# A change to a kernel

A Trainium2 kernel in Tile for eight cores. Each change is traced through the code before it is run; then its result is given, and at the end why.

## The inputs

From the reference program:

~~~python
D_MODEL = 2048
BATCH = 1
SEQ = 512
DEPTH = 1
D_MIX = D_MODEL
ATT_WIDTH = D_MIX // 2
ATT_HEADS = 16
ATT_HEAD_DIM = ATT_WIDTH // ATT_HEADS
DILATED_PATTERNS = ((128, 1), (512, 4), (2048, 16))
GLA_WIDTH = D_MIX - ATT_WIDTH
GLA_HEADS = 4
GLA_KEY_WIDTH = GLA_WIDTH // 2
GLA_DK = GLA_KEY_WIDTH // GLA_HEADS
GLA_DV = GLA_WIDTH // GLA_HEADS
GLA_GATE_RANK = 16
GLA_GATE_NORM = 16.0
GLA_CHUNK = 64
REL_BUCKETS = 32
REL_MAX_DIST = 1024
EPS = 1e-6
NEG_INF = -1e30
PROJ_SIZES = (ATT_WIDTH, ATT_WIDTH, ATT_WIDTH, ATT_WIDTH,
              GLA_KEY_WIDTH, GLA_KEY_WIDTH, GLA_WIDTH, GLA_WIDTH,
              GLA_GATE_RANK, GLA_GATE_RANK)
PROJ_COLS = int(sum(PROJ_SIZES))
PROJ_SPLITS = [int(s) for s in np.cumsum(PROJ_SIZES)[:-1]]
kernel_name = "hybrid_dilated_attn_gla_block"
_drawn_inputs = setup_float32
def setup_float32(seed: int = 0) -> dict:
    key = jax.random.key(0)
    ks = jax.random.split(key, 14)
    f32 = jnp.float32
    x = jax.random.normal(ks[0], (BATCH, SEQ, D_MODEL), f32)
    c = jax.random.normal(ks[1], (BATCH, D_MODEL), f32)
    w_cond = jax.random.normal(ks[2], (DEPTH, D_MODEL, 3 * D_MODEL), f32) * (0.5 * D_MODEL ** -0.5)
    b_cond = jax.random.normal(ks[3], (DEPTH, 3 * D_MODEL), f32) * 0.02
    w_in = jax.random.normal(ks[4], (DEPTH, D_MODEL, PROJ_COLS), f32) * (D_MODEL ** -0.5)
    gla_gate_up_fwd = jax.random.normal(ks[5], (DEPTH, GLA_GATE_RANK, GLA_KEY_WIDTH), f32) * (GLA_GATE_RANK ** -0.5)
    gla_gate_bias_fwd = jax.random.normal(ks[6], (DEPTH, GLA_KEY_WIDTH), f32) * 0.01
    gla_gate_up_bwd = jax.random.normal(ks[7], (DEPTH, GLA_GATE_RANK, GLA_KEY_WIDTH), f32) * (GLA_GATE_RANK ** -0.5)
    gla_gate_bias_bwd = jax.random.normal(ks[8], (DEPTH, GLA_KEY_WIDTH), f32) * 0.01
    gla_norm_gain = 1.0 + 0.02 * jax.random.normal(ks[9], (DEPTH, GLA_WIDTH), f32)
    rel_bias = jax.random.normal(ks[10], (REL_BUCKETS, ATT_HEADS), f32) * 0.5
    w_out = jax.random.normal(ks[11], (DEPTH, D_MIX, D_MODEL), f32) * (D_MIX ** -0.5)
    final_gain = 1.0 + 0.02 * jax.random.normal(ks[12], (D_MODEL,), f32)
    return {"x": x, "c": c, "w_cond": w_cond, "b_cond": b_cond, "w_in": w_in,
            "gla_gate_up_fwd": gla_gate_up_fwd, "gla_gate_bias_fwd": gla_gate_bias_fwd,
            "gla_gate_up_bwd": gla_gate_up_bwd, "gla_gate_bias_bwd": gla_gate_bias_bwd,
            "gla_norm_gain": gla_norm_gain, "rel_bias": rel_bias, "w_out": w_out,
            "final_gain": final_gain}
def setup_float32(seed=0):
    import zlib
    import numpy as np
    out = dict(_drawn_inputs(seed))
    spreads = {}
    factors = {'b_cond': 3.817,
     'gla_gate_up_fwd': 3.991,
     'gla_gate_bias_fwd': 49.709,
     'gla_gate_up_bwd': 3.325,
     'gla_gate_bias_bwd': 42.043,
     'gla_norm_gain': 29.018,
     'rel_bias': 5.499,
     'final_gain': 8.358}
    for name, (base, spread) in spreads.items():
        noise = np.random.default_rng([zlib.crc32(name.encode()), seed]).standard_normal(out[name].shape)
        drawn = base * np.exp(spread * noise) if base else spread * noise
        out[name] = __import__('jax').numpy.asarray(drawn.astype(out[name].dtype))
    for name, factor in factors.items():
        out[name] = (out[name] * factor).astype(out[name].dtype)
    return out
def setup_inputs():
    return {k: jnp.asarray(v).astype(jnp.bfloat16) for k, v in setup_float32(0).items()}
~~~

## The kernel

This version passes the check below.

~~~python
import numpy as np
import ml_dtypes
from concourse import mybir
import concourse.bass as bass
from concourse.libnrt import PhysicalAddress, get_dma_mask_from_physical, logical_to_physical_core_id
BF = mybir.dt.bfloat16
F32 = mybir.dt.float32
U16 = mybir.dt.uint16
ACT = mybir.ActivationFunctionType
ALU = mybir.AluOpType
GROUP = [list(range(8))]
EPS = 1e-6
def input_shard_spec():
    return {}
def _bucket(rel):
    n = np.abs(rel)
    large = 8 + (np.log(np.maximum(n, 1) / 8) / np.log(1024 / 8) * 8).astype(np.int32)
    large = np.minimum(large, 15)
    return np.where(rel > 0, 16, 0) + np.where(n < 8, n, large)
def _constants():
    delta = np.arange(1024) - 511
    bucket = _bucket(delta)
    onehot = np.zeros((32, 1024), np.float32)
    onehot[bucket, np.arange(1024)] = 1.0
    count = (np.abs(delta) <= 64).astype(np.int32)
    count += (delta % 4 == 0) & (np.abs(delta) <= 256)
    count += delta % 16 == 0
    logc = np.where(count > 0, np.log(np.maximum(count, 1)), -1e30).astype(np.float32)
    j = np.arange(128)[:, None]
    i = np.arange(128)[None, :]
    bf = ml_dtypes.bfloat16
    tri = np.stack([np.eye(128), np.eye(128)[::-1], j <= i, j >= i, (j - i) % 64 == 0], axis=1).astype(bf)
    return onehot.astype(bf), np.stack([logc, logc]), tri
def kernel(tc, ins, outs):
    nc = tc.nc
    onehot_d, logc_d, tri_d = [nc.inline_tensor(a, name=n) for a, n in zip(_constants(), ("onehot", "logc", "tri"))]
    fdram = nc.dram_tensor("fdram", [2, 1024], F32)
    x = ins["x"][0]
    wc = ins["w_cond"][0].rearrange("(p j) n -> p j n", j=16)
    wi = ins["w_in"][0].rearrange("(k p) n -> p k n", p=128)
    wo_d = ins["w_out"][0].rearrange("(k p) n -> p k n", p=128)
    out = outs[0][0]
    pid = nc.sync.partition_id()
    pidg = nc.gpsimd.partition_id()
    nc.scalar.preload_act_table_set("natural_log_exp_and_others")
    def after(a, b, kind=mybir.DependencyClass.Sync):
        tc.add_manual_dep(a.ins, b.ins.name, mybir.DependencyInfo(kind, mybir.DependencyReason.DATA), reason="pace")
    def order(a, b):
        after(a, b, mybir.DependencyClass.NoSync)
    with tc.sbuf_pool(name="sb", bufs=1) as sb, tc.psum_pool(name="ps", bufs=2) as ps:
        def T(shape, dt, name, bufs=1, tag=None):
            return sb.tile(shape, dt, name=name, bufs=bufs, tag=tag or name)
        def acc(shape, name):
            return ps.tile(shape, F32, name=name, tag="acc", bufs=4)
        def sps(shape, name):
            return ps.tile(shape, F32, name=name, tag="s", bufs=2)
        def trp(shape, name):
            return ps.tile(shape, BF, name=name, tag="tr", bufs=2)
        xab = [T([128, 2, 8, 2, 2, 64], BF, f"xab{i}", tag=f"xab{i}") for i in range(2)]
        mod = T([128, 8, 4], F32, "mod")
        wlrg = T([128, 8, 64], BF, "wlrg")
        ssg = T([128, 4], F32, "ssg")
        gvt = T([128, 4, 128], BF, "gvt")
        ggt = T([128, 4, 128], BF, "ggt")
        aall = [T([128, 8, 128], BF, f"aall{b}") for b in range(4)]
        zall = [T([128, 8, 130], F32, f"zall{b}") for b in range(4)]
        x1 = T([128, 1024], BF, "x1")
        nc.sync.dma_start(out=x1[:], in_=x[bass.ds(pid * 64, 64), :].rearrange("t (h f) -> h t f", h=2))
        tri = T([128, 5, 128], BF, "tri")
        nc.scalar.dma_start(out=tri[:], in_=tri_d[:, :, :])
        ident, flip = tri[:, 0, :], tri[:, 1, :]
        cT = T([128, 16], BF, "cT")
        nc.scalar.dma_start(out=cT[:], in_=ins["c"][0].rearrange("(p j) -> p j", j=16))
        onehot = T([32, 1024], BF, "onehot")
        nc.scalar.dma_start(out=onehot[:], in_=onehot_d[:, :])
        wlr = T([128, 64], BF, "wlr")
        wT1 = T([128, 16, 256], BF, "wT1")
        wlrp = T([128, 16, 128], BF, "wlrp")
        nc.gpsimd.memset(wlrp[:], 0.0)
        wcs = T([128, 16, 512], BF, "wcs", tag="big")
        for js in (slice(0, 4), slice(4, 8), slice(8, 12), slice(12, 14), slice(14, 16)):
            for lo, off in ((256, 0), (0, 2048)):
                nc.sync.dma_start(out=wcs[:, js, lo:lo + 256], in_=wc[:, js, bass.ds(pid * 256 + off, 256)])
        brow = T([1, 2, 256], BF, "brow")
        nc.gpsimd.dma_start(out=brow[:], in_=ins["b_cond"][0:1].rearrange("o (t n) -> o t n", t=3)[:, 0:2, bass.ds(pidg * 256, 256)])
        rel = T([32, 2], BF, "rel")
        nc.gpsimd.dma_start(out=rel[:], in_=ins["rel_bias"][:, bass.ds(pidg * 2, 2)])
        logc = []
        for hf in range(2):
            t = T([2, 512], F32, "logc", tag="g", bufs=2)
            nc.gpsimd.dma_start(out=t[:], in_=logc_d[:, hf * 512:(hf + 1) * 512])
            logc.append(t)
        nc.gpsimd.dma_start(out=wlr[:].rearrange("p (j n) -> p j n", j=2), in_=wi[:, bass.ds(pidg * 2, 2), 7168:7200])
        up = T([128, 2, 128], BF, "up")
        nc.vector.memset(up[:], 0.0)
        ones = T([1, 1], BF, "ones")
        nc.vector.memset(ones[:], 1.0)
        one128 = T([128, 128], BF, "one128")
        nc.vector.memset(one128[:], 1.0)
        zero4 = T([128, 4], BF, "zero4")
        nc.vector.memset(zero4[:], 0.0)
        nc.vector.memset(zero4[:, 0:2], 1.0)
        epst = T([128, 1], F32, "epst")
        nc.vector.memset(epst[:], EPS)
        lns = T([128, 1], F32, "lns")
        nc.vector.memset(lns[:], float(np.log(128.0 ** -0.5)))
        nhalf = T([128, 4], F32, "nhalf")
        nc.vector.memset(nhalf[:], -0.5)
        lrT = T([128, 512], BF, "lrT")
        aq = [T([128, 512], BF, f"aq{h}") for h in range(2)]
        lr1 = T([128, 64], BF, "lr1")
        nc.vector.memset(lr1[:], 0.0)
        nc.vector.memset(lr1[32:33, :], 1.0)
        pair = T([128, 128], F32, "pair")
        nc.vector.tensor_copy(pair[:], tri[:, 4, :])
        ce = T([128, 16], F32, "ce")
        nc.scalar.activation(ce[:], cT[:], ACT.Exp, scale=-1.0)
        nc.vector.tensor_scalar_add(ce[:], ce[:], 1.0)
        nc.vector.reciprocal(ce[:], ce[:])
        sc = T([128, 16], BF, "sc")
        nc.vector.tensor_mul(sc[:], ce[:], cT[:])
        sq = T([128, 1024], BF, "sq")
        ssx = T([128, 1], F32, "ssx")
        rx = T([128, 1], F32, "rx")
        nc.scalar.activation(sq[:], x1[:], ACT.Square, accum_out=ssx[:])
        pss = sps([128, 1], "pss")
        nc.tensor.matmul(pss[:], pair[:], ssx[:], start=True, stop=True)
        nc.scalar.activation(rx[:], pss[:], ACT.Ln, bias=epst[:], scale=1.0 / 2048)
        nc.scalar.activation(rx[:], rx[:], ACT.Exp, scale=-0.5)
        xn = T([128, 1024], BF, "xn")
        nc.vector.tensor_scalar(xn[:], x1[:], rx[:], None, ALU.mult)
        xT1 = [T([128, 4, 128], BF, f"xT1{i}") for i in range(2)]
        for i in range(2):
            tp = trp([128, 4, 128], "tp")
            for j in range(4):
                itp = nc.tensor.transpose(tp[:, j, :], xn[:, (4 * i + j) * 128:(4 * i + j + 1) * 128], ident)
            if i == 0:
                nc.vector.tensor_copy(xT1[i][:], tp[:])
            else:
                nc.scalar.copy(xT1[i][:], tp[:])
        gq = T([128, 512], BF, "gq")
        gk = T([128, 512], BF, "gk")
        gall = T([128, 8, 512], BF, "gall")
        shared = [t[:] for t in (*xab, mod, wlrg, lrT, gvt, ggt, gq, gk, ssg, gall, *aall, *zall)]
        with tc.collective(replica_groups=GROUP, shared_outs=shared, sems=22) as cc:
            sems = iter(cc.sems)
            def send(dst, srct):
                sem = next(sems)
                n = cc.remote_dma_broadcast_einops(dst, srct, remote_sem=sem, repeat="R p f -> S p R f")
                return lambda: cc.wait_inc(sem, n, acquire=[dst])
            def chip(arm):
                rank = arm.logical % 8
                return rank, [PhysicalAddress.from_phys(logical_to_physical_core_id(arm.logical - rank + r, 0)) for r in range(8)]
            def to(arm, pa):
                return dict(pid=pa.pnc, routing_id=pa.rid, dma_engine_mask=get_dma_mask_from_physical(arm.pa.phys, pa.phys))
            def arms():
                for arm in tc.SwitchCoreId([mybir.EngineType.Pool], n=128):
                    rank, pas = chip(arm)
                    def put(r, dst, src_, sem):
                        cc.remote_dma(dst, src_, remote_sem=sem, **to(arm, pas[r]))
                        return get_dma_mask_from_physical(arm.pa.phys, pas[r].phys).bit_count()
                    yield rank, pas, put
            def send_root(dst, srct):
                sem = next(sems)
                for rank, pas, put in arms():
                    put(0, dst[:, rank, :], srct, sem)
                    if rank == 0:
                        n = sum(get_dma_mask_from_physical(p.phys, pas[0].phys).bit_count() for p in pas)
                        cc.wait_inc(sem, n, acquire=[dst])
            rwlr = send(wlrg[:], wlr[:])
            def gather_x(i, q, k=None):
                if k is not None:
                    return send(xab[i][:, q, :, k].rearrange("p r b c -> p r (b c)"), xT1[i][:, 2 * q + k, :])
                return send(xab[i][:, q].rearrange("p r a b c -> p r (a b c)"), xT1[i][:, 2 * q:2 * q + 2, :].rearrange("p a b -> p (a b)"))
            rx = [gather_x(0, 0)]
            pm = sps([128, 4], "pm")
            order(nc.tensor.matmul(pm[:], ident, zero4[:], start=True, stop=False, skip_group_check=True), itp)
            bro = [brow[:, 1, 0:128], brow[:, 1, 128:256], brow[:, 0, 0:128], brow[:, 0, 128:256]]
            for n in range(4):
                nc.tensor.matmul(pm[:, n:n + 1], bro[n], ones[:], start=False, stop=False, skip_group_check=True)
            for j in range(16):
                for n in range(4):
                    ipm = nc.tensor.matmul(pm[:, n:n + 1], wcs[:, j, n * 128:(n + 1) * 128], sc[:, j:j + 1],
                                     start=False, stop=(j == 15 and n == 3), skip_group_check=True)
                if j == 7:
                    ipm7 = ipm
            mod1 = T([128, 4], F32, "mod1")
            modi = nc.vector.tensor_copy(mod1[:], pm[:])
            rmod = send(mod[:], mod1[:])
            rx.append(gather_x(0, 1))
            fss = []
            for hf in range(2):
                cols = slice(hf * 512, (hf + 1) * 512)
                pf = sps([2, 512], "pf")
                ipf = nc.tensor.matmul(pf[:], rel[:], onehot[:, cols], start=True, stop=True)
                order(ipf, ipm)
                fs = T([2, 512], F32, "fs", tag="sbt", bufs=2)
                ifs = nc.vector.tensor_add(fs[:], pf[:], logc[hf][:])
                order(ifs, modi)
                fss.append(fs)
                if hf == 0:
                    ifs0 = ifs
            rx.append(gather_x(1, 0))
            after(cc.last_trigger, ifs)
            for hf in range(2):
                order(nc.gpsimd.dma_start(out=fdram[:, hf * 512:(hf + 1) * 512], in_=fss[hf][:]), cc.last_trigger)
            gn = T([128, 1], BF, "gn")
            ign = nc.gpsimd.dma_start(out=gn[:], in_=ins["gla_norm_gain"][0, bass.ds(pidg * 128, 128)].unsqueeze(1))
            order(ign, cc.last_trigger)
            for k in range(2):
                rx.append(gather_x(1, 1, k))
                order(cc.last_trigger, ign)
            hcol = (pidg // 2) * 128
            order(nc.gpsimd.dma_start(out=up[0:16, 0, :], in_=ins["gla_gate_up_fwd"][0, :, bass.ds(hcol, 128)]), cc.last_trigger)
            order(nc.gpsimd.dma_start(out=up[16:32, 1, :], in_=ins["gla_gate_up_bwd"][0, :, bass.ds(hcol, 128)]), cc.last_trigger)
            order(nc.gpsimd.dma_start(out=up[32:33, 0, :], in_=ins["gla_gate_bias_fwd"][0:1, bass.ds(hcol, 128)]), cc.last_trigger)
            iup = nc.gpsimd.dma_start(out=up[32:33, 1, :], in_=ins["gla_gate_bias_bwd"][0:1, bass.ds(hcol, 128)])
            order(iup, cc.last_trigger)
            rwlr()
            rx[0]()
            rmod()
            for r in rx[1:]:
                r()
            def wload(name, off, gate=None):
                w = T([128, 16, 128], BF, name, tag="w", bufs=3)
                i = nc.sync.dma_start(out=w[:], in_=wi[:, :, bass.ds(off, 128)])
                if gate is not None:
                    after(i, gate)
                return w
            wi2 = ins["w_in"][0].rearrange("(h k p) n -> p h k n", p=128, h=2)
            wT1h = wT1[:].rearrange("p (h k) n -> p h k n", h=2)
            for lo, hi, gates in ((0, 2, (ipm7, modi)), (2, 4, (modi, modi)), (4, 8, (ifs0, ifs0))):
                for h in range(2):
                    i = nc.sync.dma_start(out=wT1h[:, h, lo:hi, 0:256], in_=wi2[:, h, lo:hi, bass.ds((pid // 2) * 256 + (pid % 2) * 1024 + 5120, 256)])
                    after(i, gates[h])
            w2 = T([128, 2, 16, 128], BF, "w2", tag="xab1")
            wav, wag = w2[:, 0], w2[:, 1]
            nc.scalar.copy(wlrp[:, :, 0:32], wlrg[:].rearrange("p r (j n) -> p (r j) n", j=2))
            KORDER = [q * 2 + h * 8 + k for q in range(3) for h in range(2) for k in range(2)] + [6, 14, 7, 15]
            hT = T([128, 16, 512], BF, "hT")
            for n, kt in enumerate(KORDER):
                src_ = xab[(kt % 8) // 4][:, (kt % 4) // 2, :, kt % 2, kt // 8, :]
                dst = hT[:, kt, :].rearrange("p (r t) -> p r t", r=8)
                s1, s2 = mod[:, kt // 2, kt % 2:kt % 2 + 1], mod[:, kt // 2, 2 + kt % 2:3 + kt % 2]
                if n in (2, 5, 8, 11):
                    nc.scalar.activation(dst, src_, ACT.Identity, bias=s2, scale=s1)
                else:
                    ihT = nc.vector.tensor_scalar(dst, src_, s1, s2, ALU.mult, ALU.add)
            wt = T([128, 512], BF, "wt")
            nc.vector.memset(wt[:], 0.0)
            for t in aq:
                order(nc.vector.memset(t[:], 0.0), ihT)
            wf = acc([128, 512], "wf")
            for n in range(3):
                iwf = nc.tensor.matmul(wf[:], wt[:, 0:128], wt[:], start=(n == 0), stop=(n == 2))
                order(iwf, ipf)
            pT1 = [acc([128, 256], "pT1") for _ in range(4)]
            plr = sps([128, 64], "plr")
            for n, kt in enumerate(KORDER):
                for b in range(4):
                    iT1 = nc.tensor.matmul(pT1[b][:], hT[:, kt, b * 128:(b + 1) * 128], wT1[:, kt, :], start=(n == 0), stop=(n == 15))
                    if n == 0 and b == 0:
                        order(iT1, iwf)
                    if n == 4 and b == 0:
                        iT4 = iT1
            hown = T([128, 16, 64], BF, "hown")
            hTh, hoh = [t[:].rearrange("p (h k) n -> p h k n", h=2) for t in (hT, hown)]
            for ks in (slice(0, 6), slice(6, 8)):
                order(nc.gpsimd.tensor_copy(hoh[:, :, ks, :], hTh[:, :, ks, bass.ds(pidg * 64, 64)]), iup)
            for n, kt in enumerate(KORDER):
                iplr = nc.tensor.matmul(plr[:], wlrp[:, kt, :], hown[:, kt, :], start=(n == 0), stop=(n == 15))
                if n == 0:
                    order(iplr, iT1)
            iT1 = iplr
            wg1 = T([128, 16, 128], BF, "wg1", tag="w", bufs=3)
            for q in range(2):
                for h in range(2):
                    ks = slice(8 * h + 4 * q, 8 * h + 4 * q + 4)
                    i = nc.sync.dma_start(out=wg1[:, ks, :], in_=wi[:, ks, bass.ds((pid % 2) * 512 + (pid // 2) * 128 + 4096, 128)])
                    after(i, iT4)
            K = tc.keep_in_program_order
            ev = T([128, 2, 4, 128], BF, "ev")
            ilr = K(nc.vector.tensor_copy(lr1[0:32, :], plr[0:32, :]))
            waq = T([128, 16, 128], BF, "waq", tag="w", bufs=3)
            for h, gate in ((0, ihT), (1, ilr)):
                for q in range(2):
                    ks = slice(8 * q + 4 * h, 8 * q + 4 * h + 4)
                    after(nc.sync.dma_start(out=waq[:, ks, :], in_=wi[:, ks, bass.ds(pid * 128, 128)]), gate)
            rlr = send(lrT[:].rearrange("p (r t) -> p r t", r=8), lr1[:])
            rlr()
            for b in range(4):
                iev = K(nc.scalar.copy(ev[:, :, b, :], pT1[b][:, 0:256].rearrange("p (s f) -> p s f", s=2)))
            wak = wload("wak", pid * 128 + 1024, iev)
            sv, sg = next(sems), next(sems)
            for rank, pas, put in arms():
                t, sem = (ggt, sg) if rank % 2 else (gvt, sv)
                for half in range(2):
                    put(rank - rank % 2 + half, t[:], ev[:, half], sem)
            cc.wait_inc(sv, 16, acquire=[gvt[:]])
            cc.wait_inc(sg, 16, acquire=[ggt[:]])
            def part(w, p, lo, hi, cols=slice(0, 512)):
                for n in range(lo, hi):
                    kt = KORDER[n]
                    i = K(nc.tensor.matmul(p[:], w[:, kt, :], hT[:, kt, cols], start=(n == 0), stop=(n == 15)))
                    if n == 0:
                        order(i, iT1)
            pg = sps([128, 512], "pg")
            part(wg1, pg, 0, 8)
            pzs = []
            for d in range(2):
                pz = acc([128, 512], "pz")
                K(nc.tensor.matmul(pz[:], up[:, d, :], lrT[:], start=True, stop=True))
                u = T([128, 512], F32, "u", bufs=2)
                K(nc.scalar.activation(u[:], pz[:], ACT.Abs))
                K(nc.scalar.activation(u[:], u[:], ACT.Exp, scale=-1.0))
                K(nc.scalar.activation(u[:], u[:], ACT.Ln, bias=1.0))
                pzs.append((pz, u))
            part(wg1, pg, 8, 16)
            gqk1 = T([128, 512], BF, "gqk1")
            igqk = K(nc.scalar.copy(gqk1[:], pg[:]))
            sq_sem, sk_sem = next(sems), next(sems)
            for rank, pas, put in arms():
                t, sem = (gk, sk_sem) if rank % 2 else (gq, sq_sem)
                for half in range(2):
                    put(rank - rank % 2 + half, t[:], gqk1[:], sem)
            cc.wait_inc(sq_sem, 16, acquire=[gq[:]])
            cc.wait_inc(sk_sem, 16, acquire=[gk[:]])
            M = T([128, 2, 896], F32, "M", tag="xab0")
            iM = K(nc.gpsimd.dma_start(out=M[:], in_=bass.AP(fdram, 0, [[1, 128], [1024, 2], [1, 896]])))
            after(iM, igqk)
            for t in zall:
                K(nc.gpsimd.memset(t[:], 0.0))
            for h, gate in ((0, iev), (1, igqk)):
                after(nc.sync.dma_start(out=w2[:, 0, 8 * h:8 * h + 8, :], in_=wi[:, 8 * h:8 * h + 8, bass.ds(pid * 128 + 2048, 128)]), gate)
            pq = acc([128, 512], "pq")
            part(waq, pq, 0, 16)
            fac = {}
            for d in range(2):
                pz, u = pzs[d]
                g = T([128, 512], F32, "g", bufs=2)
                K(nc.vector.scalar_tensor_tensor(g[:], pz[:], 0.0, u[:], ALU.min, ALU.subtract))
                cs = T([128, 513], F32, f"cs{d}")
                nc.vector.memset(cs[:, 0:1], 0.0)
                K(nc.vector.tensor_tensor_scan(cs[:, 1:513], g[:], g[:], 0.0, ALU.add, ALU.bypass))
                C = cs[:, 1:513] if d == 0 else cs[:, 0:512]
                m = T([128, 4], F32, f"m{d}")
                K(nc.vector.tensor_copy(m[:], cs[:, 64:512:128]))
                D = T([128, 4, 128], F32, "D", bufs=2)
                K(nc.vector.tensor_tensor(D[:], C.rearrange("p (c i) -> p c i", c=4), m[:].unsqueeze(2).to_broadcast([128, 4, 128]), ALU.subtract))
                sq_ = 1.0 / 16 if d == 0 else -1.0 / 16
                fq = T([128, 512], BF, f"fq{d}")
                fk = T([128, 512], BF, f"fk{d}")
                ifk = K(nc.scalar.activation(fk[:], D[:].rearrange("p c i -> p (c i)"), ACT.Exp, scale=-sq_))
                K(nc.scalar.activation(fq[:], D[:].rearrange("p c i -> p (c i)"), ACT.Exp, scale=sq_, bias=lns[:]))
                dm = T([128, 3], F32, f"dm{d}")
                K(nc.vector.tensor_tensor(dm[:], m[:, 1:4], m[:, 0:3], ALU.subtract))
                f = T([128, 3], F32, f"f{d}")
                ifac = K(nc.scalar.activation(f[:], dm[:], ACT.Exp, scale=1.0 / 16))
                if d == 0:
                    ifac0 = ifk
                fac[d] = (fq, fk, f)
            pqr = pq[:].rearrange("p (b t) -> p b t", b=4)[:, :, ::-1]
            iaq = K(nc.scalar.activation(aq[0][0:64, :].rearrange("p (b t) -> p b t", b=4), pqr[0:64], ACT.Copy, scale=0.125))
            wg = T([128, 16, 256], BF, "wg")
            after(nc.sync.dma_start(out=wg[:], in_=wc[:, :, bass.ds(pid * 256 + 4096, 256)]), ifac0)
            bg = T([128, 2], BF, "bg")
            for n in range(2):
                after(nc.sync.dma_start(out=bg[:, n:n + 1], in_=ins["b_cond"][0, bass.ds(pid * 256 + 4096 + n * 128, 128)].unsqueeze(1)), ifac0)
            pk = sps([128, 512], "pk")
            ak = T([128, 512], BF, "ak")
            wo = T([128, 16, 256], BF, "wo", tag="wT1")
            after(nc.sync.dma_start(out=wo[:, 8:16, :], in_=wo_d[:, 8:16, bass.ds(pid * 256, 256)]), iaq)
            for lo in (0, 8):
                after(nc.sync.dma_start(out=wag[:, lo:lo + 4, :], in_=wi[:, lo:lo + 4, bass.ds(pid * 128 + 3072, 128)]), iaq)
            big2 = T([128, 8192], BF, "big2", tag="big")
            PTall = big2[:, 0:4096].rearrange("p (u k t) -> p u k t", u=8, k=4)
            av = T([128, 4, 128], BF, "av")
            sag = T([128, 512], F32, "sag")
            sgg = T([128, 4, 128], F32, "sgg")
            sps_, dens, rds, PTs, Ps = {}, {}, {}, {}, {}
            def S(u):
                b, h = divmod(u, 2)
                sps_[u] = sps([128, 512], "s")
                K(nc.tensor.matmul(sps_[u][:], aq[h][:, b * 128:(b + 1) * 128], ak[:], start=True, stop=True))
            sbts = {}
            def Xv(u):
                b, h = divmod(u, 2)
                if h == 0:
                    dens[b] = T([128, 2], F32, "den", bufs=4)
                sbt = T([128, 512], F32, "sbt", bufs=2)
                nm = T([128, 1], F32, "nm", bufs=4)
                K(nc.vector.tensor_tensor_reduce(sbt[:], sps_[u][:], M[:, h, 384 - 128 * b:896 - 128 * b], -1.0, 3e38, ALU.add, ALU.min, accum_out=nm[:]))
                sbts[u] = sbt, nm
            def Xa(u):
                b, h = divmod(u, 2)
                sbt, nm = sbts[u]
                Ps[u] = T([128, 512], BF, "P", bufs=2)
                K(nc.scalar.activation(Ps[u][:], sbt[:], ACT.Exp, bias=nm[:], scale=-1.0, accum_out=dens[b][:, h:h + 1]))
            def X(u):
                Xv(u)
                Xa(u)
            def PTr(u, eng):
                b, h = divmod(u, 2)
                ptp = trp([128, 512], "ptp")
                for k in range(4):
                    K(nc.tensor.transpose(ptp[:, k * 128:(k + 1) * 128], Ps[u][:, k * 128:(k + 1) * 128], ident))
                PTs[u] = PTall[:, u]
                dst = PTs[u].rearrange("p a b -> p (a b)")
                K(nc.vector.tensor_copy(dst, ptp[:]) if eng == 0 else nc.scalar.copy(dst, ptp[:]))
                if h == 1:
                    rds[b] = T([128, 2], F32, "rd", bufs=4)
                    K(nc.vector.reciprocal(rds[b][:], dens[b][:]))
            def gate_tanh(p):
                th = T([128, 256], F32, "th", bufs=2)
                K(nc.scalar.activation(th[:], p[:], ACT.Tanh, scale=0.5))
                return th
            def gate_mul(p, th, dst):
                K(nc.vector.scalar_tensor_tensor(dst, th[:], 1.0, p[:], ALU.add, ALU.mult))
            pvs = {}
            def vproj(b, lo=0, hi=16):
                if lo == 0:
                    pvs[b] = acc([128, 128], "pT2")
                p = pvs[b]
                for n in range(lo, hi):
                    kt = KORDER[n]
                    K(nc.tensor.matmul(p[:], hT[:, kt, b * 128:(b + 1) * 128], wav[:, kt, :], start=(n == 0), stop=(n == 15)))
                if hi == 16:
                    K(nc.scalar.activation(av[:, b, :], p[:], ACT.Copy, scale=0.5))
            qts, atts, Ss, st1 = {}, {}, {}, {}
            kts = {}
            def gla_scale():
                for d in range(2):
                    kts[d] = T([128, 512], BF, f"kt{d}")
                    K(nc.vector.tensor_mul(kts[d][:], gk[:], fac[d][1][:]))
                for d in range(2):
                    qts[d] = T([128, 512], BF, f"qt{d}")
                    K(nc.vector.tensor_mul(qts[d][:], gq[:], fac[d][0][:]))
            def gla_kk(d):
                seq = [0, 1, 2] if d == 0 else [3, 2, 1]
                pt = trp([128, 4, 128], "pt")
                for c in seq:
                    K(nc.tensor.transpose(pt[:, c, :], kts[d][:, c * 128:(c + 1) * 128], ident))
                kk = T([128, 4, 128], BF, f"kk{d}")
                lo = min(seq)
                K(nc.scalar.copy(kk[:, lo:lo + 3, :], pt[:, lo:lo + 3, :]))
                st1[d] = (kk, seq)
            def gla_att(d):
                pa = acc([128, 4, 128], "pa")
                for c in range(4):
                    cc_ = slice(c * 128, (c + 1) * 128)
                    K(nc.tensor.matmul(pa[:, c, :], kts[d][:, cc_], qts[d][:, cc_], start=True, stop=True))
                atts[d] = T([128, 4, 128], BF, f"att{d}")
                K(nc.vector.scalar_tensor_tensor(atts[d][:], pa[:], 3e38, tri[:, 2 + d:3 + d, :].to_broadcast([128, 4, 128]), ALU.min, ALU.mult))
            pkvs = {}
            def gla_kv(d):
                kk, seq = st1[d]
                pkvs[d] = acc([128, 4, 128], "pkv")
                for c in seq:
                    K(nc.tensor.matmul(pkvs[d][:, c, :], kk[:, c, :], gvt[:, c, :], start=True, stop=True))
            def gla_states():
                for d in range(2):
                    Ss[d] = T([128, 4, 128], BF, f"S{d}")
                U = [None, None]
                for n in range(3):
                    for d in range(2):
                        (kk, seq), f, pkv = st1[d], fac[d][2], pkvs[d]
                        c = seq[n]
                        fi, tgt = (c, c + 1) if d == 0 else (c - 1, c - 1)
                        if n == 0:
                            Un = T([128, 128], F32, "U", bufs=4)
                            K(nc.vector.tensor_copy(Un[:], pkv[:, c, :]))
                        else:
                            cp = seq[n - 1]
                            fp = cp if d == 0 else cp - 1
                            Un = T([128, 128], F32, "U", bufs=4)
                            K(nc.vector.scalar_tensor_tensor(Un[:], U[d], f[:, fp:fp + 1], pkv[:, c, :], ALU.mult, ALU.add))
                        U[d] = Un[:]
                        K(nc.scalar.activation(Ss[d][:, tgt, :], U[d], ACT.Copy, scale=f[:, fi:fi + 1]))
            gla_scale()
            K(nc.vector.tensor_scalar(aq[1][64:128, :].rearrange("p (b t) -> p b t", b=4), pqr[64:128], 0.125, None, ALU.mult))
            part(wak, pk, 0, 9)
            gla_kk(0)
            gla_kk(1)
            gla_att(0)
            part(wak, pk, 9, 12)
            gla_att(1)
            dmt = T([128, 1], F32, "dmt")
            K(nc.scalar.activation(dmt[:], epst[:], ACT.Tanh))
            thg = T([128, 512], F32, "thg", tag="u", bufs=2)
            K(nc.scalar.activation(thg[:], ggt[:].rearrange("p b f -> p (b f)"), ACT.Tanh, scale=0.5))
            part(wak, pk, 12, 16)
            K(nc.scalar.copy(ak[:], pk[:]))
            gla_kv(0)
            gla_kv(1)
            gla_states()
            def gate_column():
                pgc = acc([128, 2], "pgc")
                K(nc.tensor.matmul(pgc[:], ident, zero4[:, 2:4], start=True, stop=False, skip_group_check=True))
                for j in range(16):
                    for n in range(2):
                        K(nc.tensor.matmul(pgc[:, n:n + 1], wg[:, j, n * 128:(n + 1) * 128], sc[:, j:j + 1],
                                           start=False, stop=(j == 15 and n == 1), skip_group_check=True))
                gc = T([128, 2], F32, "gc")
                K(nc.vector.tensor_tensor(gc[:], pgc[:], bg[:], ALU.add))
                gh = T([128, 4], BF, "gh")
                K(nc.vector.tensor_copy(gh[:, 0:2], gc[:]))
                K(nc.vector.tensor_tensor(gh[:, 2:4], gc[:], gh[:, 0:2], ALU.subtract))
                dg = T([128, 4, 128], BF, "dg")
                K(nc.vector.tensor_tensor(dg[:], tri[:, 0:1, :].to_broadcast([128, 4, 128]), gh[:].unsqueeze(2).to_broadcast([128, 4, 128]), ALU.mult))
                return dg
            def gate_rows(dg):
                pgate = acc([128, 256], "pgate")
                for i in range(2):
                    K(nc.tensor.matmul(pgate[:], one128[:], dg[:, 2 * i:2 * i + 2, :].rearrange("p a f -> p (a f)"), start=(i == 0), stop=(i == 1)))
                K(nc.scalar.copy(gate[:], pgate[:]))
            gate = T([128, 256], F32, "gate")
            def fold(eng, kts):
                for kt in kts:
                    K(eng.tensor_tensor(wo[:, kt, :], wo[:, kt, :], gate[:], ALU.mult))
            vproj(0)
            S(0)
            S(1)
            X(0)
            X(1)
            K(nc.vector.scalar_tensor_tensor(sgg[:].rearrange("p b f -> p (b f)"), thg[:], 1.0, ggt[:].rearrange("p b f -> p (b f)"), ALU.add, ALU.mult))
            vproj(1)
            o_ps = acc([128, 4, 128], "o_ps")
            for c in range(4):
                ops = [(atts[0][:, c, :], gvt[:, c, :]), (atts[1][:, c, :], gvt[:, c, :])]
                if c > 0:
                    ops.append((qts[0][:, c * 128:(c + 1) * 128], Ss[0][:, c, :]))
                if c < 3:
                    ops.append((qts[1][:, c * 128:(c + 1) * 128], Ss[1][:, c, :]))
                for n, (l, r) in enumerate(ops):
                    K(nc.tensor.matmul(o_ps[:, c, :], l, r, start=(n == 0), stop=(n == len(ops) - 1)))
            ssg1 = T([128, 4], F32, "ssg1")
            for c in range(4):
                junk = T([128, 128], BF, "junk", bufs=2)
                ijunk = K(nc.scalar.activation(junk[:], o_ps[:, c, :], ACT.Square, accum_out=ssg1[:, c:c + 1]))
            ss_sem = next(sems)
            for rank, pas, put in arms():
                put(rank ^ 1, ssg[:], ssg1[:], ss_sem)
            cc.wait_inc(ss_sem, 16, acquire=[ssg[:]])
            after(nc.sync.dma_start(out=wo[:, 0:8, :], in_=wo_d[:, 0:8, bass.ds(pid * 256, 256)]), ijunk)
            for lo in (4, 12):
                after(nc.sync.dma_start(out=wag[:, lo:lo + 4, :], in_=wi[:, lo:lo + 4, bass.ds(pid * 128 + 3072, 128)]), ijunk)
            xs = T([128, 4, 256], BF, "xs")
            after(nc.sync.dma_start(out=xs[:], in_=x.rearrange("(b p) d -> p b d", p=128)[:, :, bass.ds(pid * 256, 256)]), ijunk)
            fg = T([128, 256], BF, "fg")
            after(nc.sync.dma_start(out=fg[:], in_=ins["final_gain"][bass.ds(pid * 256, 256)].unsqueeze(0).to_broadcast([128, 256])), ijunk)
            S(2)
            X(2)
            dg = gate_column()
            PTr(0, 0)
            vproj(2)
            S(3)
            PTr(1, 0)
            gate_rows(dg)
            X(3)
            vg = T([128, 4], F32, "vg")
            K(nc.vector.tensor_tensor(vg[:], ssg[:], ssg1[:], ALU.add))
            K(nc.vector.tensor_scalar(vg[:], vg[:], 4.0 / 256, 4.0 * EPS, ALU.mult, ALU.add))
            rg = T([128, 4], F32, "rg")
            K(nc.gpsimd.tensor_tensor(rg[:], vg[:], nhalf[:], ALU.pow))
            fold(nc.gpsimd, range(8, 14))
            S(4)
            PTr(2, 1)
            X(4)
            vproj(3)
            S(5)
            PTr(3, 0)
            pag = [acc([128, 256], "pag") for _ in range(2)]
            part(wag, pag[0], 0, 6, slice(0, 256))
            gf = T([128, 4, 128], BF, "gf")
            for c in range(4):
                K(nc.vector.scalar_tensor_tensor(gf[:, c, :], o_ps[:, c, :], rg[:, c:c + 1], sgg[:, c, :], ALU.mult, ALU.mult))
            X(5)
            S(6)
            PTr(4, 1)
            part(wag, pag[0], 6, 8, slice(0, 256))
            ptg = trp([128, 512], "ptg")
            for c in range(4):
                K(nc.tensor.transpose(ptg[:, c * 128:(c + 1) * 128], gf[:, c, :], ident))
            gT = T([128, 512], BF, "gT")
            K(nc.vector.tensor_scalar(gT[:], ptg[:], gn[:], None, ALU.mult))
            wgall = send(gall[:], gT[:])
            K(cc.last_trigger)
            wgall()
            fold(nc.gpsimd, [14, 15, 0, 1, 2, 3])
            X(6)
            part(wag, pag[0], 8, 10, slice(0, 256))
            S(7)
            part(wag, pag[0], 10, 13, slice(0, 256))
            PTr(5, 0)
            part(wag, pag[0], 13, 16, slice(0, 256))
            Xv(7)
            th = gate_tanh(pag[0])
            Xa(7)
            gate_mul(pag[0], th, sag[:, 0:256])
            part(wag, pag[1], 0, 3, slice(256, 512))
            PTr(6, 1)
            def attn(b):
                a = T([128, 2, 64], BF, "a", bufs=2)
                oa = sps([128, 2, 64], "oa")
                for h in range(2):
                    for k in range(4):
                        K(nc.tensor.matmul(oa[:, h, :], PTs[2 * b + h][:, k, :], av[:, k, h * 64:h * 64 + 64], start=(k == 0), stop=(k == 3)))
                K(nc.vector.tensor_tensor(a[:], oa[:], rds[b][:].unsqueeze(2).to_broadcast([128, 2, 64]), ALU.mult))
                return a
            def attn_out(b, a):
                pta = sps([128, 128], "pta")
                K(nc.tensor.matmul(pta[:], a[:].rearrange("p h e -> p (h e)"), flip, start=True, stop=True))
                aT = T([128, 128], BF, "aT", bufs=2)
                K(nc.vector.tensor_tensor(aT[:], pta[:], sag[:, b * 128:(b + 1) * 128], ALU.mult))
                w = send(aall[b][:], aT[:])
                K(cc.last_trigger)
                w()
            a0 = attn(0)
            a1 = attn(1)
            part(wag, pag[1], 3, 8, slice(256, 512))
            PTr(7, 0)
            attn_out(0, a0)
            attn_out(1, a1)
            fold(nc.vector, range(4, 6))
            part(wag, pag[1], 8, 16, slice(256, 512))
            gate_mul(pag[1], gate_tanh(pag[1]), sag[:, 256:512])
            a2 = attn(2)
            a3 = attn(3)
            fold(nc.vector, range(6, 7))
            py = {}
            def y_g(b, h=0, halves=1):
                w = 256 // halves
                py.setdefault(b, [acc([128, w], "py") for _ in range(halves)])
                p, cols = py[b][h], slice(h * w, (h + 1) * w)
                for kt in range(8):
                    K(nc.tensor.matmul(p[:], gall[:, kt, b * 128:(b + 1) * 128], wo[:, 8 + kt, cols], start=(kt == 0), stop=False))
            zs = {}
            def y_a(b, h=0):
                halves = len(py[b])
                w = 256 // halves
                if h == 0:
                    zs[b] = T([128, 130], F32, "z", bufs=4)
                    if halves == 1:
                        nc.gpsimd.memset(zs[b][:, 129:130], 0.0)
                z, p = zs[b], py[b][h]
                cols = slice(h * w, (h + 1) * w)
                for kt in range(8):
                    K(nc.tensor.matmul(p[:], aall[b][:, kt, :], wo[:, kt, cols], start=False, stop=(kt == 7)))
                junk2 = T([128, 256], BF, "junk2", bufs=2)
                y = T([128, 256], F32, "y", bufs=2)
                K(nc.vector.tensor_tensor(y[:, 0:w], p[:], xs[:, b, cols], ALU.add))
                K(nc.vector.tensor_tensor(z[:, 0:128].bitcast(BF)[:, cols], y[:, 0:w], fg[:, cols], ALU.mult))
                isq = K(nc.scalar.activation(junk2[:, 0:w], y[:, 0:w], ACT.Square, accum_out=z[:, 128 + h:129 + h]))
                if h == halves - 1:
                    send_root(zall[b], z[:])
                return isq
            rrs, ots = {}, {}
            sts, rrs, ots = {}, {}, {}
            def total(b):
                sts[b] = T([128, 1], F32, "st", bufs=4)
                K(nc.vector.tensor_reduce(sts[b][:], zall[b][:, :, 128:130], axis=mybir.AxisListType.XY, op=ALU.add))
                rrs[b] = T([128, 1], F32, "rr", bufs=4)
                K(nc.scalar.activation(rrs[b][:], sts[b][:], ACT.Ln, bias=epst[:], scale=1.0 / 2048))
                K(nc.scalar.activation(rrs[b][:], rrs[b][:], ACT.Exp, scale=-0.5))
            def invert(b):
                ots[b] = T([128, 8, 256], BF, "ot", tag="w", bufs=3)[:]
            def rescale(b, lo, hi, eng=nc.vector, gate=None):
                src_, dst = zall[b][:, lo:hi, 0:128].bitcast(BF), ots[b][:, lo:hi, :]
                if eng is nc.vector:
                    K(eng.tensor_scalar(dst, src_, rrs[b][:], None, ALU.mult))
                elif eng is nc.gpsimd:
                    K(eng.tensor_tensor(dst, src_, rrs[b][:].unsqueeze(2).to_broadcast([128, hi - lo, 256]), ALU.mult))
                else:
                    K(eng.activation(dst, src_, ACT.Copy, scale=rrs[b][:]))
                i = nc.sync.dma_start(out=out[b * 128:(b + 1) * 128, lo * 256:hi * 256], in_=dst.rearrange("p a f -> p (a f)"))
                if gate is not None:
                    after(i, gate)
            K(nc.scalar.preload_act_table_set("natural_log_exp_and_others"))
            y_g(0)
            attn_out(2, a2)
            attn_out(3, a3)
            fold(nc.vector, range(7, 8))
            y_a(0)
            y_g(1)
            y_a(1)
            y_g(2)
            total(0)
            invert(0)
            rescale(0, 0, 4)
            rescale(0, 4, 6, nc.scalar)
            rescale(0, 6, 8, nc.gpsimd)
            y_a(2)
            total(1)
            y_g(3, 0, 2)
            y_a(3, 0)
            invert(1)
            rescale(1, 0, 2)
            y_g(3, 1, 2)
            y_a(3, 1)
            rescale(1, 2, 6)
            rescale(1, 6, 8, nc.scalar)
            total(2)
            invert(2)
            rescale(2, 0, 4)
            rescale(2, 6, 8, nc.scalar)
            total(3)
            rescale(2, 4, 6)
            invert(3)
            rescale(3, 0, 2)
            rescale(3, 6, 8, nc.scalar)
            rescale(3, 2, 6)
~~~

## The check

Each version is built for the chip and then run in the instruction-level simulator with its race detector on. The run must end, and the outputs must be finite and agree with the reference within bounds. A version can fail by a data race, a semaphore race, a deadlock, NaN or inf, wrong values, a read of memory that it has not written, or a refusal by the build. The simulator fills memory that was never written with NaN and refuses most reads of bytes that still belong to an earlier tile. Tile gives a tile its slot at its first write; tiles of one tag take their slots in the order in which the code first writes them, while other ready work may be reordered; a deadlock over slots is found when the kernel is built.

## Change 1, to the kernel above

~~~diff
--- before.py
+++ after.py
@@ -71,8 +71,9 @@
         ident, flip = tri[:, 0, :], tri[:, 1, :]
         cT = T([128, 16], BF, "cT")
         nc.scalar.dma_start(out=cT[:], in_=ins["c"][0].rearrange("(p j) -> p j", j=16))
-        onehot = T([32, 1024], BF, "onehot")
-        nc.scalar.dma_start(out=onehot[:], in_=onehot_d[:, :])
+        onehot = T([128, 1024], BF, "onehot")
+        nc.vector.memset(onehot[:], 0.0)
+        nc.scalar.dma_start(out=onehot[0:32, :], in_=onehot_d[:, :])
         wlr = T([128, 64], BF, "wlr")
         wT1 = T([128, 16, 256], BF, "wT1")
         wlrp = T([128, 16, 128], BF, "wlrp")
@@ -83,8 +84,9 @@
                 nc.sync.dma_start(out=wcs[:, js, lo:lo + 256], in_=wc[:, js, bass.ds(pid * 256 + off, 256)])
         brow = T([1, 2, 256], BF, "brow")
         nc.gpsimd.dma_start(out=brow[:], in_=ins["b_cond"][0:1].rearrange("o (t n) -> o t n", t=3)[:, 0:2, bass.ds(pidg * 256, 256)])
-        rel = T([32, 2], BF, "rel")
-        nc.gpsimd.dma_start(out=rel[:], in_=ins["rel_bias"][:, bass.ds(pidg * 2, 2)])
+        rel = T([128, 2], BF, "rel")
+        nc.vector.memset(rel[:], 0.0)
+        nc.gpsimd.dma_start(out=rel[0:32, :], in_=ins["rel_bias"][:, bass.ds(pidg * 2, 2)])
         logc = []
         for hf in range(2):
             t = T([2, 512], F32, "logc", tag="g", bufs=2)
@@ -173,7 +175,16 @@
                     return send(xab[i][:, q, :, k].rearrange("p r b c -> p r (b c)"), xT1[i][:, 2 * q + k, :])
                 return send(xab[i][:, q].rearrange("p r a b c -> p r (a b c)"), xT1[i][:, 2 * q:2 * q + 2, :].rearrange("p a b -> p (a b)"))
             rx = [gather_x(0, 0)]
+            wt = T([128, 512], BF, "wt")
+            nc.vector.memset(wt[:], 0.0)
+            wf = acc([128, 512], "wf")
+            def warm(n, prev):
+                for _ in range(n):
+                    i = nc.tensor.matmul(wf[:], wt[:, 0:128], wt[:], start=True, stop=True)
+                    order(i, prev)
+                return i
             pm = sps([128, 4], "pm")
+            iwf = None
             order(nc.tensor.matmul(pm[:], ident, zero4[:], start=True, stop=False, skip_group_check=True), itp)
             bro = [brow[:, 1, 0:128], brow[:, 1, 128:256], brow[:, 0, 0:128], brow[:, 0, 128:256]]
             for n in range(4):
@@ -182,6 +193,10 @@
                 for n in range(4):
                     ipm = nc.tensor.matmul(pm[:, n:n + 1], wcs[:, j, n * 128:(n + 1) * 128], sc[:, j:j + 1],
                                      start=False, stop=(j == 15 and n == 3), skip_group_check=True)
+                    if iwf is not None:
+                        order(ipm, iwf)
+                if j in (7, 11, 13):
+                    iwf = warm(2, ipm)
                 if j == 7:
                     ipm7 = ipm
             mod1 = T([128, 4], F32, "mod1")
@@ -246,14 +261,9 @@
                     nc.scalar.activation(dst, src_, ACT.Identity, bias=s2, scale=s1)
                 else:
                     ihT = nc.vector.tensor_scalar(dst, src_, s1, s2, ALU.mult, ALU.add)
-            wt = T([128, 512], BF, "wt")
-            nc.vector.memset(wt[:], 0.0)
+            iwf = warm(3, ipf)
             for t in aq:
                 order(nc.vector.memset(t[:], 0.0), ihT)
-            wf = acc([128, 512], "wf")
-            for n in range(3):
-                iwf = nc.tensor.matmul(wf[:], wt[:, 0:128], wt[:], start=(n == 0), stop=(n == 2))
-                order(iwf, ipf)
             pT1 = [acc([128, 256], "pT1") for _ in range(4)]
             plr = sps([128, 64], "plr")
             for n, kt in enumerate(KORDER):
@@ -588,16 +598,15 @@
             wgall()
             fold(nc.gpsimd, [14, 15, 0, 1, 2, 3])
             X(6)
-            part(wag, pag[0], 8, 10, slice(0, 256))
+            part(wag, pag[0], 8, 13, slice(0, 256))
             S(7)
-            part(wag, pag[0], 10, 13, slice(0, 256))
+            part(wag, pag[0], 13, 16, slice(0, 256))
             PTr(5, 0)
-            part(wag, pag[0], 13, 16, slice(0, 256))
             Xv(7)
             th = gate_tanh(pag[0])
             Xa(7)
             gate_mul(pag[0], th, sag[:, 0:256])
-            part(wag, pag[1], 0, 3, slice(256, 512))
+            part(wag, pag[1], 0, 6, slice(256, 512))
             PTr(6, 1)
             def attn(b):
                 a = T([128, 2, 64], BF, "a", bufs=2)
@@ -617,12 +626,12 @@
                 w()
             a0 = attn(0)
             a1 = attn(1)
-            part(wag, pag[1], 3, 8, slice(256, 512))
+            part(wag, pag[1], 6, 9, slice(256, 512))
             PTr(7, 0)
             attn_out(0, a0)
             attn_out(1, a1)
             fold(nc.vector, range(4, 6))
-            part(wag, pag[1], 8, 16, slice(256, 512))
+            part(wag, pag[1], 9, 16, slice(256, 512))
             gate_mul(pag[1], gate_tanh(pag[1]), sag[:, 256:512])
             a2 = attn(2)
             a3 = attn(3)
~~~

### Trace

1. The diff, hunk by hunk.
 - `onehot` goes from 32 to 128 partitions, with a vector memset to 0.0 and the DMA narrowed to `onehot[0:32, :]`.
 - `rel` gets the same treatment: [128, 2], memset, DMA into `rel[0:32, :]`.
 - `wt`, its memset and `wf` (PSUM tag `acc`) move up to just after the first `gather_x`; a helper `warm` appears.
 - In the `pm` loop, `warm(2, ipm)` runs at j = 7, 11, 13, and later `pm` matmuls are ordered behind it.
 - The old `wt`/`wf` block becomes `iwf = warm(3, ipf)`.
 - The `part(wag, pag[0], ...)` and `part(wag, pag[1], ...)` ranges are cut at other points.

2. `onehot` and `rel`. Does the wider contraction read rows that nobody wrote? `nc.tensor.matmul(pf[:], rel[:], onehot[:, cols], ...)` now contracts 128 partitions. Rows 32..127 of both tiles come from the memsets under the same tile names, and rows 0..31 from the DMAs. Rows 32..127 add 0 × 0, so `pf` keeps its values at shape [2, 512].

3. Could a memset land after the DMA and erase the data? The memset on vector and the DMA on the scalar or gpsimd queue overlap on rows 0..31 of one tile. The memset is traced first, so Tile records the write-after-write and makes the DMA wait; the matmul depends on both writers. The memsets have no inputs, so neither DMA queue can be stuck behind them. Space: a 32-partition tile already reserved its bytes on all partitions, 2048 B for `onehot` and 4 B for `rel`, so the growth is zero.

4. `wt` at its new place. `nc.vector.memset(wt[:], 0.0)` is traced before any `warm` matmul, writes the full [128, 512], and `wt` has its own tag with one slot. The later `wt` tile is removed, so the name is not allocated twice. The memset waits for nothing. Every `warm` reads `wt[:, 0:128]` and `wt[:]`, both inside the written bytes.

5. Legality of the helper's matmul: stationary 128×128 bf16, moving 128×512 bf16, output 512 fp32 = 2048 B, exactly one bank in `wf`. `start=True, stop=True` each time means every call is a whole group that overwrites. Nothing reads `wf`, and zeros are finite.

6. Does `start=True` in the middle of the open `pm` accumulation damage `pm`? `pm` starts with `start=True, stop=False` and accumulates through j = 15. The Trainium skill's PSUM page states that a first matmul clears the written-bits over the 2 KiB bank holding its output, and only that bank. `pm` is tag `s`, `wf` is tag `acc`; the tags have 2 and 4 slots, `tr` has 2, which makes eight one-bank slots. `pm` and `wf` are both live and therefore lie in different banks. Its bits survive, and columns 0..3 go on adding.

7. The order edges, run by hand. For j = 0..7 `iwf` is None and no edge is added. After j = 7, n = 3, `warm(2, ipm)` gives two matmuls behind `ipm`; they write the same tile, so the second also follows the first. At j = 8, n = 0, `order(ipm, iwf)` puts the `pm` matmul after the second warm one. At j = 11 the next pair follows j = 11, n = 3; at j = 12 the `pm` matmuls follow that pair. At j = 13 again; j = 14 and 15 follow it. Every edge points from later code to earlier code on one engine. Is there a cycle? `ipm7` is taken after `warm`, but `ipm` itself is not rebound by the helper, so it still names j = 7, n = 3. `modi` follows the last `pm` matmul, `ipf` is ordered behind the last `ipm`, and `warm(3, ipf)` behind the second `ipf`. No cycle.

8. Slots of `acc`. `wf` is the first tile of that tag and is first written at j = 7. Between there and the end of `warm(3, ipf)` no other `acc` tile exists: `pss`, `pm`, `pf` are tag `s`, `tp` is tag `tr`. Then four `pT1` tiles want four slots; three are free and the fourth needs `wf` released. The last access of `wf` is the third matmul of `warm(3, ipf)`, which depends only on `ipf`, `wt` and the earlier warms. The first `pT1` matmul is ordered behind it by `order(iT1, iwf)`. So `wf` is released before the fourth `pT1`, without waiting on any `pT1`. No slot deadlock.

9. Reuse of the `wf` bank by `pT1`: both are written by TensorE, and the skill's TensorE page says matmuls start and complete in program order. These use the full array rather than row tiles. No other engine reads `wf`, so the bank has no second party while it is `wf`.

10. The `pag[0]` ranges: 0–6, 6–8, 8–13, 13–16. Each n in 0..15 occurs once, start at 0 and stop at 15. `gate_tanh(pag[0])` still follows n = 15. The ranges of `pag[1]`: 0–6, 6–9, 9–16; complete, and its gate follows the last part. The middle boundary 9 is shared by the end of one call and the start of the next, with nothing doubled.

11. Do the shifted parts block anything under `keep_in_program_order`? `S(7)` needs the `s` slot of `S(5)`, freed by `X(5)`, which is earlier. `PTr(5, 0)` still precedes `Xa(7)`, so `Ps[5]` frees its `P` slot (bufs=2) before `Ps[7]` is written. `pag[1]` n = 0..5 reads KORDER entries 0, 1, 8, 9, 2, 3 of `wag`, loaded behind `iaq` and already used by `pag[0]`; n = 6..8 reads chunks that `pag[0]` also used. `PTr(6, 1)` needs `Ps[6]` from `X(6)`, earlier. The order in which `acc`, `s` and `tr` tiles are first written is unchanged.

12. Semaphores: the diff adds or removes no send, `put` or `wait_inc`; the 22 `sems` are drawn as before. The triggers that hang on `ifs` and `ign` keep their edges.

13. Weighing. No step leaves an open fault. The riskiest new access is the `wf` write inside the open `pm` group; the separate `acc` and `s` banks close it. Next is the contraction over rows 32..127 of `onehot` and `rel`, closed by the two memsets. The forecast is that the version builds, ends and agrees with the reference.

Verdict before the run: it passes the check (chance of passing: 92 in 100).

### Result

The version passed the check.

## Why change 1 passed

A near version read memory that it had not written, or went out of bounds:

~~~text
concourse.bass_interp.WorkerFailure: Worker process crashed during simulation: 1 (exit code 1), 3 (exit code 1), 4 (exit code 1), 5 (exit code 1), 7 (exit code 1)
Worker 1 raised RuntimeError: Attempt to read data for sbuf tensor aq0_170 (id: 41) accessed memory that's partially uninitialized
(The other workers' errors are in this exception's `raised`, and on stderr.)
~~~

From that version to this one:

~~~diff
--- before.py
+++ after.py
@@ -263,4 +263,6 @@
                     ihT = nc.vector.tensor_scalar(dst, src_, s1, s2, ALU.mult, ALU.add)
             iwf = warm(3, ipf)
+            for t in aq:
+                order(nc.vector.memset(t[:], 0.0), ihT)
             pT1 = [acc([128, 256], "pT1") for _ in range(4)]
             plr = sps([128, 64], "plr")
~~~

The forecast of a pass holds. The closest place is the hunk that removes the old `wt`/`wf` block: the lines `for t in aq:` and `order(nc.vector.memset(t[:], 0.0), ihT)` stand inside it and survive.

Each `aq` tile is [128, 512], but only half its partitions receive projections: `aq[0][0:64, :]` from the scaled copy, `aq[1][64:128, :]` from the vector operation. `S(u)` contracts all 128 partitions of `aq[h][:, b * 128:(b + 1) * 128]` with `ak[:]`. The other 64 rows must be zero, and only the memset writes them.

The near version lacks exactly these two lines, and its run reports that a read of `aq0_170` met "partially uninitialized" memory. The likely reader is the matmul of `S(0)`, which covers rows 64..127; the message names the tensor, not the instruction. The deciding rule, that unwritten bytes may as a rule not be read, comes from the message and the stated check.

The other main risk, `start=True` groups in `wf` inside the open `pm` group, is closed by the separate tags `acc` and `s`: the PSUM page says the clear covers only the written bank.

On a chip. No chip run of this version is shown, and a pass in the simulator leaves that open.

The trace in hindsight. The forecast was right; steps 6 and 8 decided the `warm` placement: separate banks, and `wf` released before the fourth `pT1`. The gap is an omission: step 1 reduces the hunk with the old block to `warm(3, ipf)`, and no later step asks who writes the unused 64 partitions of each `aq` tile, the very place where the near version failed. The pass settles, in the build and the simulator, the doubts over the written-bits of `pm`, the order edges and slot release. No step rested on left-out lines.

To carry over. When a block is moved out from around a memset, check that the memset survives for every tile that is written on part of its partitions and read by a matmul over all of them.
